# A change to a kernel

A Trainium2 kernel in Tile for eight cores. Each change is traced through the code before it is run; then its result is given, and at the end why.

## The inputs

From the reference program:

~~~python
D_MODEL = 1024
BATCH = 1
SEQ = 512
DEPTH = 1
PLE_DIM = 256
D_FF = 2816
POOL_WIDTH = 512
POOL_WINDOWS = (2, 4, 8, 16)
POOL_GROUPS = len(POOL_WINDOWS)
POOL_GROUP_DIM = POOL_WIDTH // POOL_GROUPS
HEAD_DIM = 64
N_Q_HEADS = 8
N_KV_HEADS = 2
Q_PER_KV = N_Q_HEADS // N_KV_HEADS
ATTN_WIDTH = N_Q_HEADS * HEAD_DIM
KV_WIDTH = N_KV_HEADS * HEAD_DIM
WINDOW = 128
BLOCK = 128
MIX_IN = POOL_WIDTH + ATTN_WIDTH + 2 * KV_WIDTH
MIX_OUT = POOL_WIDTH + ATTN_WIDTH
EPS = 1e-6
NEG_INF = -1e30
kernel_name = "hymba_pool_swa_sink_macaron_ple"
_drawn_inputs = setup_float32
def setup_float32(seed: int = 0) -> dict:
    key = jax.random.key(0)
    ks = jax.random.split(key, 24)
    f32 = jnp.float32
    def w(k, shape, fan_in):
        return jax.random.normal(k, shape, f32) * (fan_in ** -0.5)
    def gain(k, shape):
        return 1.0 + 0.05 * jax.random.normal(k, shape, f32)
    L = DEPTH
    return {
        "x": jax.random.normal(ks[0], (BATCH, SEQ, D_MODEL), f32),
        "p": jax.random.normal(ks[1], (DEPTH, BATCH, SEQ, PLE_DIM), f32),
        "ffn1_norm": gain(ks[2], (L, D_MODEL)),
        "ffn1_w_gate": w(ks[3], (L, D_MODEL, D_FF), D_MODEL),
        "ffn1_w_up": w(ks[4], (L, D_MODEL, D_FF), D_MODEL),
        "ffn1_w_down": w(ks[5], (L, D_FF, D_MODEL), D_FF),
        "mix_norm": gain(ks[6], (L, D_MODEL)),
        "w_in": w(ks[7], (L, D_MODEL, MIX_IN), D_MODEL),
        "pool_w": w(ks[8], (L, POOL_GROUPS, POOL_GROUP_DIM, POOL_GROUP_DIM), POOL_GROUP_DIM),
        "pool_scale": gain(ks[9], (L, POOL_WIDTH)),
        "q_norm": gain(ks[10], (L, HEAD_DIM)),
        "k_norm": gain(ks[11], (L, HEAD_DIM)),
        "attn_sinks": jax.random.normal(ks[12], (L, N_Q_HEADS), f32),
        "pool_out_norm": gain(ks[13], (L, POOL_WIDTH)),
        "attn_out_norm": gain(ks[14], (L, ATTN_WIDTH)),
        "w_out": w(ks[15], (L, MIX_OUT, D_MODEL), MIX_OUT),
        "ffn2_norm": gain(ks[16], (L, D_MODEL)),
        "ffn2_w_gate": w(ks[17], (L, D_MODEL, D_FF), D_MODEL),
        "ffn2_w_up": w(ks[18], (L, D_MODEL, D_FF), D_MODEL),
        "ffn2_w_down": w(ks[19], (L, D_FF, D_MODEL), D_FF),
        "ple_norm": gain(ks[20], (L, D_MODEL)),
        "w_ple_gate": w(ks[21], (L, D_MODEL, D_MODEL), D_MODEL),
        "w_ple_proj": w(ks[22], (L, PLE_DIM, D_MODEL), PLE_DIM),
    }
def setup_float32(seed=0):
    import zlib
    import numpy as np
    out = dict(_drawn_inputs(seed))
    spreads = {}
    factors = {'attn_sinks': 6.033, 'ffn2_norm': 4.132, 'ple_norm': 8.0}
    for name, (base, spread) in spreads.items():
        noise = np.random.default_rng([zlib.crc32(name.encode()), seed]).standard_normal(out[name].shape)
        drawn = base * np.exp(spread * noise) if base else spread * noise
        out[name] = __import__('jax').numpy.asarray(drawn.astype(out[name].dtype))
    for name, factor in factors.items():
        out[name] = (out[name] * factor).astype(out[name].dtype)
    return out
def setup_inputs():
    return {k: jnp.asarray(v).astype(jnp.bfloat16) for k, v in setup_float32(0).items()}
~~~

## The kernel

This version passes the check below.

~~~python
import numpy as np
import ml_dtypes
import concourse.bass as bass
from concourse import mybir
BF = mybir.dt.bfloat16
F32 = mybir.dt.float32
I32 = mybir.dt.int32
ALU = mybir.AluOpType
ACT = mybir.ActivationFunctionType
AX = mybir.AxisListType
G8 = [list(range(8))]
EPS = 1e-6
MAGIC = 1594953885.75
RS_A = 2.25330494
RS_B = 2.28251861
WINDOWS = (2, 4, 8, 16)
def input_shard_spec():
    c8 = ("core_a", "core_b", "hbm")
    return {
        "ffn1_w_gate": (None, None, c8),
        "ffn1_w_up": (None, None, c8),
        "ffn1_w_down": (None, c8, None),
        "ffn2_w_gate": (None, None, c8),
        "ffn2_w_up": (None, None, c8),
        "ffn2_w_down": (None, c8, None),
    }
def _tables():
    sel = np.zeros((128, 2, 32), np.float32)
    for p in range(128):
        for m in range(2):
            sel[p, m, 16 * m + p % 16] = 0.25
    blk = np.zeros((128, 128), np.float32)
    blk[:64, :64] = 1 / 64
    blk[64:, 64:] = 1 / 64
    rep = np.zeros((128, 128), np.float32)
    for j in range(4):
        rep[j, 32 * j:32 * j + 32] = 1.0
    cst = np.concatenate([np.eye(128, dtype=np.float32), blk, sel.reshape(128, 64), rep], axis=1)
    quad = np.zeros((128, 128), np.float32)
    for p in range(128):
        quad[p, p % 32::32] = 1.0 / 1024
    r = np.arange(32)[:, None]
    kk = np.arange(160)[None, :]
    band = (kk > r) & (kk <= r + 128)
    masks = np.zeros((9, 128, 160), np.float32)
    cnt = np.zeros((9, 128, 128), np.float32)
    for c in range(9):
        ok = band & (kk >= (128 - 32 * c if c < 8 else 0))
        masks[c] = np.tile(np.where(ok, 0.0, -1e30), (4, 1))
        for g, w in enumerate(WINDOWS):
            pos = np.arange(32) + (32 * c if c < 8 else 256)
            cnt[c, :, 32 * g:32 * g + 32] = 1.0 / np.minimum(pos + 1, w)
    return cst.astype(ml_dtypes.bfloat16), quad, masks.astype(ml_dtypes.bfloat16), cnt
def kernel(tc, ins, outs):
    nc = tc.nc
    out = outs[0]
    cst_np, quad_np, masks_np, cnt_np = _tables()
    cst_d = nc.inline_tensor(cst_np, "cst_tab")
    quad_d = nc.inline_tensor(quad_np, "quad_tab")
    mask_d = nc.inline_tensor(masks_np, "mask_tab")
    cnt_d = nc.inline_tensor(cnt_np, "cnt_tab")
    with (
        tc.manual_schedule(engines={mybir.EngineType.PE, mybir.EngineType.Pool, mybir.EngineType.SP}),
        tc.sbuf_pool(name="w", bufs=1) as wp,
        tc.sbuf_pool(name="a", bufs=2) as ap,
        tc.psum_pool(name="pgu", bufs=3) as pgu,
        tc.psum_pool(name="px", bufs=1) as pxp,
        tc.psum_pool(name="pm", bufs=2) as pm,
    ):
        V, S, T, SP, G = nc.vector, nc.scalar, nc.tensor, nc.sync, nc.gpsimd
        def wt(shape, dt, name):
            return wp.tile(shape, dt, name=name)
        def bank(ch, shape, dt=F32):
            return pm.tile(shape, dt, name=f"m{ch}", tag=f"m{ch}")
        x = ins["x"]
        xt = {}
        xv = [x[0, ch * 256:(ch + 1) * 256, :].rearrange("(s m r) d -> m s r d", m=2, r=16) for ch in range(2)]
        xtt = [wt([128, 2, 1024], BF, f"xt{ch}") for ch in range(2)]
        for ch in range(2):
            for m in range(2):
                xt[ch, m] = xtt[ch][:, m, :]
        w1g = wt([128, 8, 352], BF, "w1g")
        w1u = wt([128, 8, 352], BF, "w1u")
        w2g = wt([128, 8, 352], BF, "w2g")
        w2u = wt([128, 8, 352], BF, "w2u")
        w1d = wt([128, 3, 1024], BF, "w1d")
        w2d = wt([128, 3, 1024], BF, "w2d")
        cst = wt([128, 448], BF, "cst")
        ident = cst[:, 0:128]
        blk = cst[:, 128:256]
        sel = cst[:, 256:320].rearrange("p (m r) -> p m r", m=2)
        rep = cst[:, 320:448]
        gr1 = wt([8, 128], BF, "gr1")
        def load_gu(tile, name, k0, k1):
            src = ins[name][0].rearrange("(k p) f -> p k f", p=128)
            SP.dma_start(out=tile[:, k0:k1, :], in_=src[:, k0:k1, :])
        def load_d(tile, name):
            src = ins[name][0]
            SP.dma_start(out=tile[:, 0:2, :], in_=src[0:256].rearrange("(k p) f -> p k f", p=128))
            SP.dma_start(out=tile[0:96, 2, :], in_=src[256:352])
        def rows(ap_, name):
            G.dma_start(out=ap_, in_=ins[name][0].rearrange("(k p) -> k p", p=128))
        SP.dma_start(out=xt[0, 0], in_=xv[0][0])
        S.dma_start(out=xt[0, 1], in_=xv[0][1])
        rows(gr1[:], "ffn1_norm")
        SP.dma_start(out=cst[:], in_=cst_d[:, :])
        load_gu(w1g, "ffn1_w_gate", 0, 2)
        load_gu(w1u, "ffn1_w_up", 0, 2)
        load_gu(w1g, "ffn1_w_gate", 2, 5)
        load_gu(w1u, "ffn1_w_up", 2, 5)
        load_gu(w1g, "ffn1_w_gate", 5, 8)
        load_gu(w1u, "ffn1_w_up", 5, 8)
        for m in range(2):
            SP.dma_start(out=xt[1, m], in_=xv[1][m])
        load_d(w1d, "ffn1_w_down")
        gr = wt([64, 128], BF, "gr")
        xown = wt([64, 1024], BF, "xown")
        onef = wt([1, 128], F32, "onef")
        epsf = wt([1, 32], F32, "epsf")
        sk = wt([128, 2], F32, "sk")
        one1k = wt([128, 128], BF, "one1k")
        one512 = wt([128, 128], BF, "one512")
        H = wt([128, 20, 192], BF, "H")
        V.memset(gr[:], 0.0)
        V.memset(one1k[:], 1.0 / 1024)
        V.memset(one512[:], 1.0 / 512)
        V.memset(onef[:], 1.0)
        V.memset(epsf[:], EPS)
        V.memset(H[:, 0:4, :], 0.0)
        oneb = wt([128, 128], BF, "oneb")
        V.memset(oneb[:], 1.0)
        win = wt([128, 8, 1280], BF, "win")
        wo = wt([128, 8, 1024], BF, "wo")
        wpg = wt([128, 8, 1024], BF, "wpg")
        wpp = xtt[0]
        w_in = ins["w_in"][0].rearrange("(k p) f -> p k f", p=128)
        SP.dma_start(out=win[:, :, 1024:1280], in_=w_in[:, :, 1024:1280])
        SP.dma_start(out=win[:, :, 0:512], in_=w_in[:, :, 0:512])
        pw = wt([128, 4, 128], BF, "pw")
        SP.dma_start(out=pw[:], in_=ins["pool_w"][0].rearrange("g c d -> c g d"))
        pid_v = nc.vector.partition_id()
        early = wt([128, 1], BF, "early")
        V.tensor_copy(early[:], oneb[:, bass.ds(pid_v, 1)])
        snk = wt([4, 2], BF, "snk")
        mkl = wt([128, 2, 160], BF, "mkl")
        icnt = wt([128, 2, 128], F32, "icnt")
        quad = wt([128, 128], F32, "quad")
        pown = wt([64, 256], BF, "pown")
        def pool_loads():
            pid_g = nc.gpsimd.partition_id()
            for ch in range(2):
                G.dma_start(out=xown[32 * ch:32 * ch + 32, :], in_=x[0, bass.ds(pid_g * 32 + 256 * ch, 32), :])
            rows(gr[8:16, :], "mix_norm")
            rows(gr[16:24, :], "ffn2_norm")
            rows(gr[24:32, :], "ple_norm")
            rows(gr[32:36, :], "pool_scale")
            rows(gr[36:40, :], "pool_out_norm")
            G.dma_start(out=gr[40:44, :].rearrange("j (g d) -> j g d", g=2),
                        in_=ins["attn_out_norm"][0].rearrange("(g j d) -> j g d", g=2, j=4))
            for i, name in ((44, "q_norm"), (45, "k_norm")):
                G.dma_start(out=gr[i:i + 1, :].rearrange("o (a d) -> o a d", a=2),
                            in_=ins[name][0:1, :].unsqueeze(1).broadcast_to((1, 2, 64)))
            G.dma_start(out=snk[:], in_=ins["attn_sinks"][0].rearrange("(g j) -> j g", g=2))
            G.dma_start(out=mkl[:, 0, :], in_=mask_d[bass.ds(pid_g, 1), :, :].rearrange("o p f -> (o p) f"))
            G.dma_start(out=mkl[:, 1, :], in_=mask_d[8, :, :])
            G.dma_start(out=icnt[:, 0, :], in_=cnt_d[bass.ds(pid_g, 1), :, :].rearrange("o p f -> (o p) f"))
            G.dma_start(out=icnt[:, 1, :], in_=cnt_d[8, :, :])
            G.dma_start(out=quad[:], in_=quad_d[:, :])
            for ch in range(2):
                G.dma_start(out=pown[32 * ch:32 * ch + 32, :], in_=ins["p"][0, 0, bass.ds(pid_g * 32 + 256 * ch, 32), :])
        def gate(tile, src):
            G.tensor_copy(tile[0:1, 0, 0:1], src)
        def load_wo(i):
            if i == 0:
                SP.dma_start(out=wo[:, 0:4, :], in_=ins["w_out"][0, 0:512, :].rearrange("(k p) n -> p k n", p=128))
            else:
                for g in range(2):
                    SP.dma_start(out=wo[64 * g:64 * g + 64, 4:8, :],
                                 in_=ins["w_out"][0, 512 + 256 * g:768 + 256 * g, :].rearrange("(j d) n -> d j n", j=4))
        gT = wt([128, 48], F32, "gT")
        def gcol(r0, n, w):
            return gT[:, r0:r0 + n].unsqueeze(2).broadcast_to((128, n, w))
        def small_setup():
            ps = pxp.tile([128, 64], BF, name="x", tag="x")
            T.transpose(ps[:], gr[:], ident[0:64, 0:64])
            V.tensor_copy(gT[:, 8:48], ps[:, 8:48])
            V.tensor_scalar(gT[:, 44:45], ps[:, 44:45], 0.125, None, ALU.mult)
            ps = pxp.tile([128, 2], F32, name="x", tag="x")
            T.matmul(ps[:], lhsT=rep[0:4, :], rhs=snk[:], start=True, stop=True)
            V.tensor_copy(sk[:], ps[:])
        def rsq(name, src, shape):
            r = ap.tile(shape, F32, name=name)
            t = ap.tile(shape, F32, name=name + "_t")
            V.tensor_scalar(r[:].bitcast(I32), src.bitcast(I32), -0.5, MAGIC, ALU.mult, ALU.add)
            V.tensor_tensor(t[:], r[:], r[:], ALU.mult)
            V.tensor_tensor(t[:], t[:], src, ALU.mult)
            V.scalar_tensor_tensor(t[:], t[:], -RS_A, t[:], ALU.add, ALU.mult)
            V.scalar_tensor_tensor(r[:], t[:], RS_B, r[:], ALU.add, ALU.mult)
            return r
        h1T = [wt([128, 8, 256], BF, f"h1T{ch}") for ch in range(2)]
        def x_stats(ch):
            ms = wt([128, 2], F32, f"xms{ch}")
            h = [xt[ch, m] for m in range(2)]
            junk = yss[0]
            S.activation(junk[:, 1, :], xt[ch, 1], ACT.Square, scale=1.0 / 32, accum_out=ms[:, 1:2])
            V.scalar_tensor_tensor(junk[:, 0, :], xt[ch, 0], 1.0 / 1024, xt[ch, 0], ALU.mult, ALU.mult, accum_out=ms[:, 0:1])
            V.tensor_scalar(ms[:], ms[:], EPS, None, ALU.add)
            r = rsq("rx", ms[:], [128, 2])
            V.tensor_scalar(h[0], xt[ch, 0], r[:, 0:1], None, ALU.mult)
            if ch == 0:
                S.activation(h[1], xt[ch, 1], ACT.Copy, scale=r[:, 1:2])
            else:
                V.tensor_scalar(h[1], xt[ch, 1], r[:, 1:2], None, ALU.mult)
            return h
        def x_trans(ch, h):
            hT = h1T[ch]
            if ch == 0:
                ps = pxp.tile([128, 8], BF, name="x", tag="x")
                T.transpose(ps[:], gr1[:], ident[0:8, 0:8])
                V.tensor_copy(gT[:, 0:8], ps[:])
            for kb in range(4):
                ps = bank(kb % 2, [128, 2, 256], BF)
                for k2 in range(2):
                    k = kb * 2 + k2
                    for m in range(2):
                        T.transpose(ps[:, k2, 128 * m:128 * m + 128], h[m][:, 128 * k:128 * k + 128], ident)
                k = 2 * kb
                V.tensor_scalar(hT[:, k, :], ps[:, 0, :], gT[:, k:k + 1], None, ALU.mult)
                S.activation(hT[:, k + 1, :], ps[:, 1, :], ACT.Copy, scale=gT[:, k + 1:k + 2])
        MT = ((0, 128), (128, 128), (256, 96))
        def ffn_gu(rhs, wg, wu, aT, k_outer):
            pss = {}
            def mm(mt, k):
                o, sz = MT[mt]
                if k == 0:
                    pss[mt] = pgu.tile([128, 2, 256], F32, name="gu", tag="gu")
                ps = pss[mt]
                T.matmul(ps[:sz, 0, :], lhsT=wg[:, k, o:o + sz], rhs=rhs(k), start=(k == 0), stop=(k == 7), skip_group_check=True)
                T.matmul(ps[:sz, 1, :], lhsT=wu[:, k, o:o + sz], rhs=rhs(k), start=False, stop=(k == 7), skip_group_check=True)
            def act(mt):
                sz = MT[mt][1]
                ps = pss[mt]
                t = ap.tile([128, 256], F32, name="tanh")
                S.activation(t[:sz], ps[:sz, 0, :], ACT.Tanh, scale=0.5)
                V.scalar_tensor_tensor(t[:sz], t[:sz], 1.0, ps[:sz, 0, :], ALU.add, ALU.mult)
                V.tensor_tensor(aT[:sz, mt, :], t[:sz], ps[:sz, 1, :], ALU.mult)
            if k_outer:
                for k in range(5):
                    for mt in range(3):
                        mm(mt, k)
                    yield
                for mt in range(3):
                    for k in range(5, 8):
                        mm(mt, k)
                    act(mt)
                    if mt == 1:
                        yield
                yield
            else:
                for mt in range(3):
                    for k in range(8):
                        mm(mt, k)
                        if k == 1 and mt > 0:
                            act(mt - 1)
                        if k % 2 == 1:
                            yield
                act(2)
        def ffn_down(aT, wd, ys, yr, cc, sem):
            inc = 0
            for m in range(2):
                for h in range(2):
                    ps = pgu.tile([128, 512], F32, name="gu", tag="gu")
                    for mt in range(3):
                        sz = MT[mt][1]
                        T.matmul(ps[:], lhsT=aT[:sz, mt, 128 * m:128 * m + 128], rhs=wd[:sz, mt, 512 * h:512 * h + 512],
                                 start=(mt == 0), stop=(mt == 2))
                    dst = ys[:, m, 512 * h:512 * h + 512]
                    if h == 0:
                        V.tensor_copy(dst, ps[:])
                    else:
                        S.copy(dst, ps[:])
                    if not (m == 1 and h == 1):
                        if h == 1:
                            inc += cc.remote_dma_broadcast_einops(yr[:, m, :], ys[:, m, :], remote_sem=sem,
                                                                  rearrange="R (S r) f -> S (R r) f")
                        yield
            inc += cc.remote_dma_broadcast_einops(yr[:, 1, :], ys[:, 1, :], remote_sem=sem,
                                                  rearrange="R (S r) f -> S (R r) f")
            cc.wait_inc(sem, inc, acquire=[yr[:]])
            yield
        aTs = {}
        yrs = {}
        for ch in range(2):
            aTs[0, ch] = aTs[1, ch] = wt([128, 3, 256], BF, f"aT{ch}")
            for st in range(2):
                yrs[st, ch] = wt([128, 2, 1024], BF, f"yr{st}{ch}")
        yss = [wt([128, 2, 1024], BF, "ys")] * 2
        hdst = [H[:, 4 + 8 * ch:12 + 8 * ch, :] for ch in range(2)]
        hs = [wt([128, 192], BF, f"hs{ch}") for ch in range(2)]
        h2 = [wt([128, 8, 32], BF, f"h2{ch}") for ch in range(2)]
        h2all = [wt([128, 8, 8, 32], BF, f"h2all{ch}") for ch in range(2)]
        x2h = [wt([128, 8, 32], BF, f"x2h{ch}") for ch in range(2)]
        x2l = [wt([128, 8, 32], BF, f"x2l{ch}") for ch in range(2)]
        x1T = wt([128, 8, 2, 32], F32, "x1T")
        mg = wt([128, 8, 2, 32], BF, "mg")
        og_ = h1T
        o_ = [wt([128, 256], BF, f"o{ch}") for ch in range(2)]
        pph = [wt([128, 256], F32, f"pph{ch}") for ch in range(2)]
        def ffn(st, ch, rhs, cc, sem, k_outer=False):
            wg, wu, wd = ((w1g, w1u, w1d), (w2g, w2u, w2d))[st]
            yield from ffn_gu(rhs, wg, wu, aTs[st, ch], k_outer)
            yield from ffn_down(aTs[st, ch], wd, yss[ch], yrs[st, ch], cc, sem)
        def xsum(ps, yr):
            for m in range(2):
                for k in range(8):
                    T.matmul(ps[:, k, 16 * m:16 * m + 16], lhsT=yr[:, m, 128 * k:128 * k + 128], rhs=sel[:, 0, 0:16],
                             start=False, stop=(k == 7 and m == 1), skip_group_check=True)
        def stat(dst, n, sq, one):
            for k in range(n):
                T.matmul(dst, lhsT=one[:], rhs=sq[:, k, :], start=False, stop=False, skip_group_check=True)
            T.matmul(dst, lhsT=onef[0:1, :], rhs=epsf[0:1, :], start=False, stop=True, skip_group_check=True)
        def mid(ch, cc, sem_h):
            yr = yrs[0, ch]
            psx = bank(ch, [128, 9, 32])
            for k in range(8):
                T.matmul(psx[:, k, :], lhsT=xown[:, 128 * k:128 * k + 128], rhs=ident[0:64, 32 * ch:32 * ch + 32],
                         start=(k == 0), stop=False, skip_group_check=True)
            xsum(psx, yr)
            xsq = ap.tile([128, 8, 32], BF, name="xsq")
            S.activation(xsq[:], psx[:, 0:8, :], ACT.Square)
            x1g = ap.tile([128, 8, 32], BF, name="x1g")
            V.tensor_tensor(x1g[:, 0:4, :], psx[:, 0:4, :], gcol(8, 4, 32), ALU.mult)
            V.tensor_tensor(x1g[:, 4:8, :], psx[:, 4:8, :], gcol(12, 4, 32), ALU.mult)
            S.copy(x1T[:, :, ch, :], psx[:, 0:8, :])
            yield
            pss = psx[:, 8, :]
            pk = bank(ch, [128, 7, 32])
            offs = [1024, 1152, 0, 128, 256, 384]
            def proj(t):
                for k in range(8):
                    T.matmul(pk[:, t, :], lhsT=win[:, k, offs[t]:offs[t] + 128], rhs=x1g[:, k, :],
                             start=(t == 0 and k == 0), stop=(k == 7), skip_group_check=True)
            proj(0)
            ksq = ap.tile([128, 32], BF, name="ksq")
            S.activation(ksq[:], pk[:, 0, :], ACT.Square)
            stat(pss, 8, xsq, one1k)
            e1 = ap.tile([128, 32], F32, name="e1")
            V.tensor_scalar(e1[:], pss, EPS, None, ALU.mult)
            e1r = ap.tile([1, 4, 32], F32, name="e1r")
            V.tensor_copy(e1r[:], e1[0:1, :].unsqueeze(1).broadcast_to((1, 4, 32)))
            yield
            proj(1)
            proj(2)
            yield
            T.matmul(pk[:, 6, :], lhsT=blk, rhs=ksq[:], start=False, stop=True, skip_group_check=True)
            rk0 = ap.tile([128, 32], F32, name="rk0")
            V.tensor_tensor(rk0[:], e1[:], pk[:, 6, :], ALU.add)
            rk = rsq("rk", rk0[:], [128, 32])
            R = rsq("R", pss, [128, 32])
            for t in range(3, 6):
                proj(t)
            V.scalar_tensor_tensor(hs[ch][:, 0:32], pk[:, 0, :], gT[:, 45:46], rk[:], ALU.mult, ALU.mult)
            V.tensor_tensor(hs[ch][:, 32:192].rearrange("p (t r) -> p t r", t=5), pk[:, 1:6, :],
                            R[:].unsqueeze(1).broadcast_to((128, 5, 32)), ALU.mult)
            inc = cc.remote_dma_broadcast_einops(hdst[ch], hs[ch][:], remote_sem=sem_h, repeat="R p f -> S p R f")
            cc.wait_inc(sem_h, inc, acquire=[hdst[ch]])
            yield
            pq = bank(ch, [128, 5, 32])
            for k in range(8):
                for j in range(4):
                    for g in range(2):
                        c0 = 512 + 256 * g + 64 * j
                        T.matmul(pq[64 * g:64 * g + 64, j, :], lhsT=win[:, k, c0:c0 + 64], rhs=x1g[:, k, :],
                                 start=(j == 0 and k == 0), stop=(k == 7), tile_position=(0, 64 * g), skip_group_check=True)
                if k == 3:
                    yield
            qsq = ap.tile([128, 4, 32], BF, name="qsq")
            S.activation(qsq[:], pq[:, 0:4, :], ACT.Square)
            qn = ap.tile([128, 4, 32], BF, name="qn")
            V.tensor_scalar(qn[:], pq[:, 0:4, :], gT[:, 44:45], None, ALU.mult)
            yield
            v2 = pq[:, 4, 0:2]
            T.matmul(v2, lhsT=qsq[:].rearrange("p j r -> p (j r)"), rhs=blk[:, 0:128:64], start=False, stop=False,
                     skip_group_check=True)
            T.matmul(v2, lhsT=e1r[:].rearrange("p j r -> p (j r)"), rhs=onef[0:1, 0:2], start=False, stop=True,
                     skip_group_check=True)
            kw = ap.tile([128, 5, 32], BF, name="kw")
            vw = ap.tile([128, 5, 32], BF, name="vw")
            uw = ap.tile([128, 4, 2, 32], BF, name="uw")
            V.tensor_copy(kw[:], H[:, bass.ds(pid_v + 8 * ch, 5), 0:32])
            rq = rsq("rq", v2, [128, 2])
            sv = ap.tile([128, 2], F32, name="sv")
            V.tensor_tensor(sv[:], rq[:], v2, ALU.mult)
            V.tensor_tensor(sv[:], sv[:], sk[:], ALU.mult)
            yield
            V.tensor_copy(vw[:], H[:, bass.ds(pid_v + 8 * ch, 5), 32:64])
            V.tensor_copy(uw[:].rearrange("p g s r -> p s g r"),
                          H[:, bass.ds(pid_v + (8 * ch + 3), 2), 64:192].rearrange("p s (g r) -> p s g r", g=4))
            kwf = kw[:].rearrange("p a b -> p (a b)")
            vwf = vw[:].rearrange("p a b -> p (a b)")
            P = ap.tile([128, 2, 161], BF, name="P")
            nm = ap.tile([128, 2], F32, name="nm")
            ss = ap.tile([128, 2], F32, name="ss")
            for g in range(2):
                psS = bank(ch, [128, 161])
                T.matmul(psS[:, 0:160], lhsT=ident, rhs=mkl[:, ch, :], start=True, stop=False, skip_group_check=True)
                V.tensor_copy(psS[:, 160:161], sv[:, g:g + 1])
                for j in range(4):
                    T.matmul(psS[32 * j:32 * j + 32, 0:160], lhsT=qn[64 * g:64 * g + 64, j, :],
                             rhs=kwf[64 * g:64 * g + 64, :], start=False, stop=True, skip_group_check=True,
                             tile_position=(64 * g, 32 * j))
                V.tensor_reduce(nm[:, g:g + 1], psS[:], AX.X, ALU.max, negate=True)
                V.tensor_tensor(nm[:, g:g + 1], nm[:, g:g + 1], rq[:, g:g + 1], ALU.mult)
                S.activation(P[:, g, :], psS[:], ACT.Exp, bias=nm[:, g:g + 1], scale=rq[:, g:g + 1], accum_out=ss[:, g:g + 1])
                V.reciprocal(ss[:, g:g + 1], ss[:, g:g + 1])
                V.tensor_scalar(P[:, g, 0:160], P[:, g, 0:160], ss[:, g:g + 1], None, ALU.mult)
            yield
            psV = bank(ch, [128, 2, 128], BF)
            for h in range(2):
                T.transpose(psV[0:80, h, :], vwf[:, 80 * h:80 * h + 80], ident)
            vT = ap.tile([128, 2, 128], BF, name="vT")
            S.copy(vT[0:80], psV[0:80])
            pp, yv, ysq = pool_branch(ch, uw)
            yield
            psT = bank(ch, [128, 4, 128], BF)
            pT = ap.tile([128, 4, 128], BF, name="pT")
            for g in range(2):
                for h in range(2):
                    T.transpose(psT[0:80, 2 * g + h, :], P[:, g, 80 * h:80 * h + 80], ident)
                V.tensor_copy(pT[0:80, 2 * g:2 * g + 2], psT[0:80, 2 * g:2 * g + 2])
            pool_norm(ch, pp, yv, ysq)
            yield
            po = bank(ch, [128, 4, 32])
            for g in range(2):
                for h in range(2):
                    T.matmul(po[64 * g:64 * g + 64], lhsT=vT[0:80, h, 64 * g:64 * g + 64], rhs=pT[0:80, 2 * g + h, :],
                             start=(h == 0), stop=(h == 1), skip_group_check=True)
            osq = ap.tile([128, 4, 32], BF, name="osq")
            V.tensor_tensor(mg[:, 4:8, ch, :], po[:], gcol(40, 4, 32), ALU.mult)
            S.activation(osq[:], po[:], ACT.Square)
            stat(pp[:, 9, :], 4, osq, one512)
            V.tensor_copy(st2[:, ch, :], pp[:, 9, :])
            yield
        def pool_branch(ch, uw):
            pp = pxp.tile([128, 10, 32], F32, name="x", tag="x")
            first = True
            for g, w in enumerate(WINDOWS):
                uf = uw[:, g].rearrange("p s r -> p (s r)")
                for jj in range(w):
                    T.matmul(pp[:, g, :], lhsT=pw[:, g, :], rhs=uf[:, 32 - jj:64 - jj], start=first, stop=(jj == w - 1),
                             skip_group_check=True)
                    first = False
                T.matmul(pp[:, 4 + g, :], lhsT=pw[:, g, :], rhs=uf[:, 32:64], start=False, stop=True, skip_group_check=True)
            yv = ap.tile([128, 4, 32], F32, name="yv")
            V.tensor_tensor(yv[:], pp[:, 0:4, :], icnt[:, ch, :].rearrange("p (g r) -> p g r", g=4), ALU.mult)
            V.tensor_tensor(yv[:], yv[:], pp[:, 4:8, :], ALU.subtract)
            V.tensor_tensor(yv[:], yv[:], gcol(32, 4, 32), ALU.mult)
            ysq = ap.tile([128, 4, 32], BF, name="ysq")
            S.activation(ysq[:], yv[:], ACT.Square)
            V.tensor_tensor(yv[:], yv[:], gcol(36, 4, 32), ALU.mult)
            return pp, yv, ysq
        def pool_norm(ch, pp, yv, ysq):
            stat(pp[:, 8, :], 4, ysq, one512)
            rn = rsq("rn", pp[:, 8, :], [128, 32])
            V.tensor_tensor(mg[:, 0:4, ch, :], yv[:], rn[:].unsqueeze(1).broadcast_to((128, 4, 32)), ALU.mult)
        def wout(ps, k):
            for d in range(8):
                T.matmul(ps[:, d], lhsT=wo[:, k, 128 * d:128 * d + 128], rhs=mg[:, k],
                         start=(d == 0 and k % 4 == 0), stop=(k % 4 == 3), skip_group_check=True)
        def wout_pool():
            p2b = bank(0, [128, 8, 2, 32])
            for k in range(4):
                wout(p2b, k)
            V.tensor_tensor(x1T[:], x1T[:], p2b[:], ALU.add)
        def finish_mid(cc, semg):
            rn2 = rsq("rn2", st2[:], [128, 2, 32])
            p2a = bank(0, [128, 8, 2, 32])
            for k in range(4, 8):
                wout(p2a, k)
            x2 = wt([128, 8, 2, 32], F32, "x2")
            V.tensor_tensor(x2[:], p2a[:], rn2[:].unsqueeze(1).broadcast_to((128, 8, 2, 32)), ALU.mult)
            V.tensor_tensor(x2[:], x2[:], x1T[:], ALU.add)
            xsq2 = wt([128, 8, 2, 32], BF, "xsq2")
            S.activation(xsq2[:], x2[:], ACT.Square)
            xg2 = x1T
            V.tensor_tensor(xg2[:], x2[:], gT[:, 16:24].unsqueeze(2).unsqueeze(3).broadcast_to((128, 8, 2, 32)), ALU.mult)
            yield
            ps2 = bank(1, [128, 2, 32])
            for k in range(8):
                T.matmul(ps2[:], lhsT=one1k[:], rhs=xsq2[:, k], start=(k == 0), stop=False, skip_group_check=True)
            for ch in range(2):
                T.matmul(ps2[:, ch, :], lhsT=onef[0:1, :], rhs=epsf[0:1, :], start=False, stop=True, skip_group_check=True)
            R2 = rsq("R2", ps2[:], [128, 2, 32])
            for ch in range(2):
                V.tensor_tensor(h2[ch][:], xg2[:, :, ch, :], R2[:, ch, :].unsqueeze(1).broadcast_to((128, 8, 32)), ALU.mult)
                inc = cc.remote_dma_broadcast_einops(h2all[ch][:], h2[ch][:], remote_sem=semg[ch], repeat="R p k r -> S p R k r")
                cc.wait_inc(semg[ch], inc, acquire=[h2all[ch][:]])
            for ch in range(2):
                V.tensor_copy(x2h[ch][:], x2[:, :, ch, :])
                V.tensor_tensor(x2l[ch][:], x2[:, :, ch, :], x2h[ch][:], ALU.subtract)
            yield
        st2 = wt([128, 2, 32], F32, "st2")
        def ple_proj():
            ps = pxp.tile([128, 2, 64], BF, name="x", tag="x")
            for k in range(2):
                T.transpose(ps[:, k, :], pown[:, 128 * k:128 * k + 128], ident[0:64, 0:64])
            pT = wt([128, 2, 64], BF, "plT")
            V.tensor_copy(pT[:], ps[:])
            for ch in range(2):
                pq = pxp.tile([128, 256], F32, name="x", tag="x")
                for k in range(2):
                    for q in range(4):
                        T.matmul(pq[32 * q:32 * q + 32, :], lhsT=pT[:, k, 32 * ch:32 * ch + 32],
                                 rhs=wpp[:, k, 256 * q:256 * q + 256], start=(k == 0), stop=(k == 1),
                                 tile_position=(0, 32 * q), skip_group_check=True)
                S.activation(pph[ch][:], pq[:], ACT.Copy, scale=0.5)
        def ple(ch, cc, sem):
            yr = yrs[1, ch]
            px = pxp.tile([128, 9, 32], F32, name="x", tag="x")
            T.matmul(px[:, 0:8, :], lhsT=ident, rhs=x2h[ch][:], start=True, stop=False, skip_group_check=True)
            T.matmul(px[:, 0:8, :], lhsT=ident, rhs=x2l[ch][:], start=False, stop=False, skip_group_check=True)
            pxr = bank(ch, [128, 256])
            for q in range(4):
                o = pxr[32 * q:32 * q + 32]
                for i, xx in enumerate((x2h[ch], x2l[ch])):
                    for dd in range(2):
                        T.matmul(o[:, 128 * dd:128 * dd + 128], lhsT=xx[:, 2 * q + dd, :], rhs=ident,
                                 start=(i == 0 and dd == 0), stop=False, tile_position=(0, 32 * q), skip_group_check=True)
            yield
            for m in range(2):
                for q in range(4):
                    T.matmul(pxr[32 * q:32 * q + 32, :], lhsT=sel[:, m, :], rhs=yr[:, m, 256 * q:256 * q + 256],
                             start=False, stop=(m == 1), tile_position=(0, 32 * q), skip_group_check=True)
            xsum(px, yr)
            junk = ap.tile([128, 256], F32, name="gt")
            sq = ap.tile([128, 1], F32, name="sq")
            S.activation(junk[:], pxr[:], ACT.Square, accum_out=sq[:])
            x3g = ap.tile([128, 8, 32], BF, name="x3g")
            V.tensor_tensor(x3g[:], px[:, 0:8, :], gcol(24, 8, 32), ALU.mult)
            yield
            T.matmul(px[:, 8, 0:1], lhsT=quad[:], rhs=sq[:], start=False, stop=True, skip_group_check=True)
            pg = bank(ch, [128, 256])
            for k in range(8):
                for q in range(4):
                    T.matmul(pg[32 * q:32 * q + 32, :], lhsT=x3g[:, k, :], rhs=wpg[:, k, 256 * q:256 * q + 256],
                             start=(k == 0), stop=(k == 7), tile_position=(0, 32 * q), skip_group_check=True)
            r0 = ap.tile([128, 1], F32, name="r0")
            V.tensor_scalar(r0[:], px[:, 8, 0:1], EPS, None, ALU.add)
            R3 = rsq("R3", r0[:], [128, 1])
            V.tensor_scalar(R3[:], R3[:], 0.5, None, ALU.mult)
            t = ap.tile([128, 256], F32, name="gt")
            S.activation(t[:], pg[:], ACT.Tanh, scale=R3[:])
            V.scalar_tensor_tensor(t[:], t[:], 1.0, pph[ch][:], ALU.add, ALU.mult)
            V.tensor_tensor(o_[ch][:], t[:], pxr[:], ALU.add)
            inc = cc.remote_dma_broadcast_einops(og_[ch][:], o_[ch][:], remote_sem=sem, repeat="R p f -> S p R f")
            cc.wait_inc(sem, inc, acquire=[og_[ch][:]])
            yield
        def store(ch):
            ov = out[0, 256 * ch:256 * ch + 256, :].rearrange("(c r) (q f) -> q r c f", r=32, q=4)
            for q in range(4):
                (SP if q % 2 == 0 else S).dma_start(out=ov[q], in_=og_[ch][32 * q:32 * q + 32])
        def run(g, n=10 ** 6):
            for _ in range(n):
                try:
                    next(g)
                except StopIteration:
                    return False
            return True
        def weave(a, b, na, nb):
            la = lb = True
            while la and lb:
                la = run(a, na)
                lb = run(b, nb)
            return la, lb
        def play(order, **gens):
            for c in order:
                run(gens[c], 1)
        def warm(n):
            ps = pgu.tile([128, 512], F32, name="gu", tag="gu")
            for i in range(n):
                T.matmul(ps[:, 0:384], lhsT=oneb[:], rhs=H[:, 0:2, :], start=True, stop=True)
        def rhs2(h):
            return lambda k: h[:, :, k, :].rearrange("p s (m r) -> p m s r", m=2)
        outs1 = [yrs[0, 0][:], yrs[0, 1][:], hdst[0], hdst[1], h2all[0][:], h2all[1][:], yrs[1, 0][:]]
        with tc.collective(replica_groups=G8, shared_outs=outs1, sems=7, stream="p") as cc:
            sems = cc.sems
            pool_loads()
            warm(18)
            hx0 = x_stats(0)
            x_trans(0, hx0)
            f1a = ffn(0, 0, lambda k: h1T[0][:, k, :], cc, sems[0], True)
            run(f1a, 6)
            hx1 = x_stats(1)
            run(f1a, 1)
            x_trans(1, hx1)
            run(f1a)
            gate(wo, yss[0][0:1, 1, 0:1])
            SP.dma_start(out=win[:, :, 512:1024], in_=w_in[:, :, 512:1024])
            load_wo(0)
            load_wo(1)
            small_setup()
            f1b = ffn(0, 1, lambda k: h1T[1][:, k, :], cc, sems[1])
            mA = mid(0, cc, sems[2])
            play("fffafafaafafaffaffffffff", f=f1b, a=mA)
            run(f1b)
            gate(w2g, yss[0][0:1, 1, 0:1])
            load_gu(w2g, "ffn2_w_gate", 0, 8)
            load_gu(w2u, "ffn2_w_up", 0, 8)
            load_d(w2d, "ffn2_w_down")
            SP.dma_start(out=wpp[:], in_=ins["w_ple_proj"][0].rearrange("(k p) n -> p k n", p=128))
            mB = mid(1, cc, sems[3])
            play("abababababbbb", a=mA, b=mB)
            run(mA)
            gate(wpg, hs[1][0:1, 64:65])
            for i in range(2):
                SP.dma_start(out=wpg[:, 4 * i:4 * i + 4, :],
                             in_=ins["w_ple_gate"][0].rearrange("(k p) n -> p k n", p=128)[:, 4 * i:4 * i + 4, :])
            run(mB)
            wout_pool()
            fm = finish_mid(cc, (sems[4], sems[5]))
            run(fm)
            ple_proj()
            warm(10)
            f2a = ffn(1, 0, rhs2(h2all[0]), cc, sems[6])
            run(f2a)
        with tc.collective(replica_groups=G8, shared_outs=[yrs[1, 1][:], og_[0][:], og_[1][:]], sems=3, stream="q") as cc:
            f2b = ffn(1, 1, rhs2(h2all[1]), cc, cc.sems[0])
            pA = ple(0, cc, cc.sems[1])
            play("hhhhhhphhhhhhhh", h=f2b, p=pA)
            run(f2b)
            run(pA)
            store(0)
            pB = ple(1, cc, cc.sems[2])
            run(pB)
            store(1)
~~~

## The check

Each version is built for the chip and then run in the instruction-level simulator with its race detector on. The run must end, and the outputs must be finite and agree with the reference within bounds. A version can fail by a data race, a semaphore race, a deadlock, NaN or inf, wrong values, a read of memory that it has not written, or a refusal by the build. The simulator fills memory that was never written with NaN and refuses most reads of bytes that still belong to an earlier tile. Tile gives a tile its slot at its first write; tiles of one tag take their slots in the order in which the code first writes them, while other ready work may be reordered; a deadlock over slots is found when the kernel is built.

## Change 1, to the kernel above

~~~diff
--- before.py
+++ after.py
@@ -146,8 +146,8 @@
         icnt = wt([128, 2, 128], F32, "icnt")
         quad = wt([128, 128], F32, "quad")
         pown = wt([64, 256], BF, "pown")
+        pid_g = nc.gpsimd.partition_id()
         def pool_loads():
-            pid_g = nc.gpsimd.partition_id()
             for ch in range(2):
                 G.dma_start(out=xown[32 * ch:32 * ch + 32, :], in_=x[0, bass.ds(pid_g * 32 + 256 * ch, 32), :])
             rows(gr[8:16, :], "mix_norm")
@@ -275,7 +275,7 @@
                         T.matmul(ps[:], lhsT=aT[:sz, mt, 128 * m:128 * m + 128], rhs=wd[:sz, mt, 512 * h:512 * h + 512],
                                  start=(mt == 0), stop=(mt == 2))
                     dst = ys[:, m, 512 * h:512 * h + 512]
-                    if h == 0:
+                    if h == m:
                         V.tensor_copy(dst, ps[:])
                     else:
                         S.copy(dst, ps[:])
@@ -377,7 +377,7 @@
             qsq = ap.tile([128, 4, 32], BF, name="qsq")
             S.activation(qsq[:], pq[:, 0:4, :], ACT.Square)
             qn = ap.tile([128, 4, 32], BF, name="qn")
-            V.tensor_scalar(qn[:], pq[:, 0:4, :], gT[:, 44:45], None, ALU.mult)
+            S.activation(qn[:], pq[:, 0:4, :], ACT.Copy, scale=gT[:, 44:45])
             yield
             v2 = pq[:, 4, 0:2]
             T.matmul(v2, lhsT=qsq[:].rearrange("p j r -> p (j r)"), rhs=blk[:, 0:128:64], start=False, stop=False,
@@ -393,9 +393,9 @@
             V.tensor_tensor(sv[:], rq[:], v2, ALU.mult)
             V.tensor_tensor(sv[:], sv[:], sk[:], ALU.mult)
             yield
-            V.tensor_copy(vw[:], H[:, bass.ds(pid_v + 8 * ch, 5), 32:64])
-            V.tensor_copy(uw[:].rearrange("p g s r -> p s g r"),
-                          H[:, bass.ds(pid_v + (8 * ch + 3), 2), 64:192].rearrange("p s (g r) -> p s g r", g=4))
+            G.tensor_copy(vw[:], H[:, bass.ds(pid_g + 8 * ch, 5), 32:64])
+            G.tensor_copy(uw[:].rearrange("p g s r -> p s g r"),
+                          H[:, bass.ds(pid_g + (8 * ch + 3), 2), 64:192].rearrange("p s (g r) -> p s g r", g=4))
             kwf = kw[:].rearrange("p a b -> p (a b)")
             vwf = vw[:].rearrange("p a b -> p (a b)")
             P = ap.tile([128, 2, 161], BF, name="P")
@@ -427,7 +427,7 @@
             for g in range(2):
                 for h in range(2):
                     T.transpose(psT[0:80, 2 * g + h, :], P[:, g, 80 * h:80 * h + 80], ident)
-                V.tensor_copy(pT[0:80, 2 * g:2 * g + 2], psT[0:80, 2 * g:2 * g + 2])
+                (V.tensor_copy if g == 0 else S.copy)(pT[0:80, 2 * g:2 * g + 2], psT[0:80, 2 * g:2 * g + 2])
             pool_norm(ch, pp, yv, ysq)
             yield
             po = bank(ch, [128, 4, 32])
@@ -496,8 +496,8 @@
                 inc = cc.remote_dma_broadcast_einops(h2all[ch][:], h2[ch][:], remote_sem=semg[ch], repeat="R p k r -> S p R k r")
                 cc.wait_inc(semg[ch], inc, acquire=[h2all[ch][:]])
             for ch in range(2):
-                V.tensor_copy(x2h[ch][:], x2[:, :, ch, :])
-                V.tensor_tensor(x2l[ch][:], x2[:, :, ch, :], x2h[ch][:], ALU.subtract)
+                G.tensor_copy(x2h[ch][:], x2[:, :, ch, :])
+                G.tensor_tensor(x2l[ch][:], x2[:, :, ch, :], x2h[ch][:], ALU.subtract)
             yield
         st2 = wt([128, 2, 32], F32, "st2")
         def ple_proj():
@@ -598,10 +598,11 @@
             SP.dma_start(out=win[:, :, 512:1024], in_=w_in[:, :, 512:1024])
             load_wo(0)
             load_wo(1)
-            small_setup()
             f1b = ffn(0, 1, lambda k: h1T[1][:, k, :], cc, sems[1])
             mA = mid(0, cc, sems[2])
-            play("fffafafaafafaffaffffffff", f=f1b, a=mA)
+            play("fffff", f=f1b)
+            small_setup()
+            play("fafafaafaaffaffafffaaa", f=f1b, a=mA)
             run(f1b)
             gate(w2g, yss[0][0:1, 1, 0:1])
             load_gu(w2g, "ffn2_w_gate", 0, 8)
@@ -609,7 +610,6 @@
             load_d(w2d, "ffn2_w_down")
             SP.dma_start(out=wpp[:], in_=ins["w_ple_proj"][0].rearrange("(k p) n -> p k n", p=128))
             mB = mid(1, cc, sems[3])
-            play("abababababbbb", a=mA, b=mB)
             run(mA)
             gate(wpg, hs[1][0:1, 64:65])
             for i in range(2):
~~~

### Trace

1. The diff, hunk by hunk.
   - `pid_g = nc.gpsimd.partition_id()` moves out of `pool_loads` into the kernel body, before the collective.
   - `ffn_down`: the copy `pgu` → `ys` goes to V where `h == m`, else to S. All four (m, h) pieces are affected.
   - `mid`: `qn` is written by S (Copy, scale `gT[:, 44:45]`) from `pq`, tag `m{ch}`.
   - `mid`: `vw` and `uw` are written by G from `H` at a `pid_g` offset.
   - `mid`: the `pT` copy for g == 1 goes to S, from `psT`.
   - `finish_mid`: `x2h` and `x2l` are written by G.
   - `small_setup()` moves behind five steps of `f1b`, and the play string for `f1b`/`mA` is new.
   - `play("abababababbbb", a=mA, b=mB)` is removed.

2. `pid_g`. The first users are the `pool_loads` DMAs, `bass.ds(pid_g * 32 + 256 * ch, 32)`. The value is now made earlier in the same scope, and `pool_loads` reads it as a closure. `mid` is called later still, so the name exists at each use. Closed by the position of the assignment, above `def pool_loads`.

3. `ffn_down`. (0,0) goes to V, (0,1) to S, (1,0) to S, (1,1) to V. Each piece is a new `pgu` tile and a disjoint 512-column half of `ys[:, m]`. All four halves are written, and each send of `ys[:, m, :]` still follows both of its halves in the code. `gate(..., yss[0][0:1, 1, 0:1])` reads the (1,0) piece, now written by S, and that piece exists by then. No loss here.

4. `qn` on S. Is a [P,1] scale with Copy legal from PSUM? The Trainium skill's ScalarE page allows a per-partition pointer scale and a PSUM source. Column 44 of `gT` is written in `small_setup` by `V.tensor_scalar(gT[:, 44:45], ...)`. That call now comes after five `f` steps and before the first `a`, while `qn` is in step 6 of `mid`. The first reader of the moved columns is `gcol(8, 4, 32)` in `mid` step 1, also after it. `x_trans(1)` only reads columns 0:8, filled in `x_trans(0)`. Closed.

5. G copies of `H`. Both sides are SBUF, bf16 to bf16, so no PSUM operand reaches GpSimd. Bounds: ch 0, pid 7, `vw` takes blocks 7..11; ch 1 takes 15..19, of 20. `uw` takes pid + 8ch + 3 and the next block: 10, 11 and 18, 19. Blocks 0..3 come from the memset and 4..11 from `hdst[0]`, acquired in step 4 of `mid`. Could Pool's fixed order tie a knot? The copies sit in step 8, behind the step-4 send that every core issues earlier in the same order, so they wait on nothing behind them. Closed by that order.

6. `pT`. Chain for `psT`: PE writes pieces 0 and 1, V reads them, PE writes 2 and 3, S reads those. V and S touching one bank at once would be a collision per the skill's PSUM page. The second pair of PE writes stands between the two reads, and Tile orders different engines on one bank of a tensor. Closed.

7. `x2h`, `x2l` on G. All operands are SBUF: `x2` F32, `x2h` BF. The second instruction reads what the first wrote on the same partitions, so each Q7 core reads its own share, and Tile tracks the dependency. `x2` is not rewritten afterwards. Closed.

8. Step counts. `f1b` yields 3 × 4 = 12 in `ffn_gu` and 4 in `ffn_down`: 16. The new strings hold 5 + 11 = 16 `f`. `mid` yields 11 times: after `x1T`, `e1r`, `proj(2)`, the `H` wait, k == 3, `qn`, `sv`, `P`, `pool_branch`, `pool_norm`, `st2`. The new string holds 11 `a`, so `mA` is complete when `play` ends, and the later `run(mA)` only ends the generator. Tag `x` (one slot): the `small_setup` tiles, then `pp` of `mA`, then `pp` of `mB`; each ends before the next begins in PE order. Tag `m0` is used in the same order as before within `mA`.

9. The removed play. Its old content: `mA` had done 7 steps, and this line gave it 5 more `a` and `mB` 8 `b` (5 alternating, 3 extra). Count check: "abababababbbb" has a at 1, 3, 5, 7, 9 and b at 2, 4, 6, 8, 10, 11, 12, 13: 5 and 8. So `mB` had passed step 4, which holds `V.scalar_tensor_tensor(hs[ch][:, 0:32], ...)` and `V.tensor_tensor(hs[ch][:, 32:192]...)`.

10. What is left after the removal: `mB = mid(1, cc, sems[3])`, `run(mA)`, `gate(wpg, hs[1][0:1, 64:65])`, two `wpg` DMAs, `run(mB)`. `mid` is a generator, so creating `mB` executes none of its body. Who writes `hs[1]` before the gate? `hs = [wt([128, 192], BF, f"hs{ch}") ...]` only names the tiles. The sole writers are the two V lines in `mid` with its own `ch`; `mA` has ch 0 and writes `hs[0]`. No memset covers `hs`.

11. The gate is `G.tensor_copy(tile[0:1, 0, 0:1], src)`, an actual read of element 64 on partition 0 of `hs[1]`. The first write of that tile is in `run(mB)`, later in program order, so dependency tracking gives the read no producer; the later V write can only be ordered after it. The tile has no slot from a first write at that moment. Could the value be harmless, since `wpg` DMAs overwrite the element? Later overwriting would hide the value, but the read itself remains a read of never-written bytes, which the check refuses.

12. Weighing. The `hs[1]` read is certain on every core and every schedule, being fixed by the order of the calls. Steps 2 to 8 left no competing fault. The forecast is a failure as a read of a tile never written, caught when the gate is traced or run.

Verdict before the run: it reads memory that it has not written, or goes out of bounds (chance of passing: 4 in 100).

### Result

The version read memory that it had not written, or went out of bounds.

~~~text
concourse.bass_interp.WorkerFailure: Worker process crashed during simulation: 1 (exit code 1), 2 (exit code 1), 3 (exit code 1), 4 (exit code 1), 5 (exit code 1), 6 (exit code 1), 7 (exit code 1), 8 (exit code 1)
Worker 1 raised RuntimeError: Attempt to read data for sbuf tensor hs1_180 (id: 46) accessed memory that's uninitialized
(The other workers' errors are in this exception's `raised`, and on stderr.)
~~~

## Trying a fix

Steps 10 and 11 found it: the message's `hs1_180` is `hs[1]`, read by `gate(wpg, hs[1][0:1, 64:65])` on the workers, all eight of which crashed. Four steps of `mB` ahead of that gate supply both writes; `mA`, already finished, needs none.

~~~diff
--- before.py
+++ after.py
@@ -611,4 +611,5 @@
             SP.dma_start(out=wpp[:], in_=ins["w_ple_proj"][0].rearrange("(k p) n -> p k n", p=128))
             mB = mid(1, cc, sems[3])
+            run(mB, 4)
             run(mA)
             gate(wpg, hs[1][0:1, 64:65])
~~~

Step 4 of `mid` writes all 192 columns of `hs[1]` and sends it, so the gate gets a producer. Pool then runs send, gate, and the `vw`/`uw` copies; none waits on later Pool work. PE order is unchanged, because `run(mB)` continues directly, and tag `x` is first needed in step 9. The remaining risk is a fault in the Pool copies or the new interleaving that the crash hid. Chance of passing: 88 in 100.

The patched version passed the check.

The passing run confirms that four steps of `mB` give the gate its producer; the patched version was not run on a chip. The patch cures the fault and keeps every line of the change. It gives up starting the `wpg` loads before `hs[1]` is written. Moving the gate and those loads behind `run(mB)` would also order them. The gates on `wo` and `w2g` already read a written piece of `ys`.

## Why change 1 failed

The rule comes from the check: a copy's read needs an earlier write of the same bytes, even when its value is thrown away. In the kernel before the change, the eight `b` steps of the deleted play string protected the gate, since they took `mB` past step 4 of `mid`, which holds both writes.

On a chip (not run), the stray value would go to `wpg[0:1, 0, 0:1]`, which the first following `wpg` DMA overwrites before any matmul reads it. By the code only the checker objects; the gate merely loses its meaning as a delay.

The trace in hindsight. The forecast was right, and steps 9 to 11 decided it. The counts of 16 yields for `f1b` and 11 for `mid` recount correctly.

Step 1 is false in "All four (m, h) pieces are affected": changing `h == 0` to `h == m` alters the engine only for (1,0) and (1,1), two pieces. Step 3 lists the engines correctly.

Step 12 left open "traced or run"; the message settles it as simulation. The patched version keeps the other edits, so the check raised nothing against the moved `pid_g`, the Pool copies or the S copies, though no run tested any of these hunks alone.

To carry over. When a change deletes or re-cuts a schedule string that advances generators, recount which steps have run before each later line that reads a buffer they write, including small gate copies whose value is thrown away.
